# A change to a kernel

A Trainium2 kernel in Tile. Each change is traced through the code before it is run; then its result is given, and at the end why.

## The inputs

From the reference program:

~~~python
D_MODEL = 1024
BATCH = 1
SEQ = 512
DEPTH = 2
GRID_W = 64
CTX_LEN = 256
NORM_EPS = 1e-6
N_MOD = 6
POOL_WINDOWS = (2, 4, 8, 16)
POOL_GROUP = 64
POOL_WIDTH = POOL_GROUP * len(POOL_WINDOWS)
N_HEADS = 8
N_KV_HEADS = 2
HEAD_DIM = 64
Q_PER_KV = N_HEADS // N_KV_HEADS
ATTN_WIDTH = N_HEADS * HEAD_DIM
KV_WIDTH = N_KV_HEADS * HEAD_DIM
Q_BLOCK = 128
ROPE_THETA = 10000.0
HG_HEADS = 4
HG_DK = 64
HG_DV = 64
HG_WIDTH = HG_HEADS * HG_DK
HG_CHUNK = 16
D_FF = ((8 * D_MODEL + 3 * 256 - 1) // (3 * 256)) * 256
IN_SIZES = (POOL_WIDTH,
            ATTN_WIDTH, KV_WIDTH, KV_WIDTH,
            HG_WIDTH, HG_WIDTH,
            HG_WIDTH, HG_WIDTH,
            HG_WIDTH,
            D_MODEL, D_MODEL, D_MODEL)
IN_WIDTH = sum(IN_SIZES)
IN_SPLITS = tuple(int(s) for s in np.cumsum(IN_SIZES)[:-1])
kernel_name = "hybrid_pool_gqa_hgrn2_dit_trunk"
_drawn_inputs = setup_inputs
def setup_inputs(seed: int = 0) -> dict:
    key = jax.random.key(seed)
    ks = jax.random.split(key, 24)
    f32 = jnp.float32
    nrm = lambda k, shape, s: jax.random.normal(k, shape, f32) * s
    return {
        'x': nrm(ks[0], (BATCH, SEQ, D_MODEL), 1.0),
        'c': nrm(ks[1], (BATCH, D_MODEL), 1.0),
        'ctx': nrm(ks[2], (BATCH, CTX_LEN, D_MODEL), 1.0),
        'c_ctx': nrm(ks[3], (D_MODEL,), 1.0),
        'w_ada': nrm(ks[4], (DEPTH, D_MODEL, N_MOD * D_MODEL), 0.5 * D_MODEL ** -0.5),
        'b_ada': nrm(ks[5], (DEPTH, N_MOD * D_MODEL), 0.01),
        'norm1_w': 1.0 + nrm(ks[6], (DEPTH, D_MODEL), 0.02),
        'w_in': nrm(ks[7], (DEPTH, D_MODEL, IN_WIDTH), D_MODEL ** -0.5),
        'pool_w': nrm(ks[8], (DEPTH, len(POOL_WINDOWS), POOL_GROUP, POOL_GROUP), POOL_GROUP ** -0.5),
        'pool_scale': 1.0 + nrm(ks[9], (DEPTH, POOL_WIDTH), 0.1),
        'q_norm_w': 1.0 + nrm(ks[10], (DEPTH, HEAD_DIM), 0.02),
        'k_norm_w': 1.0 + nrm(ks[11], (DEPTH, HEAD_DIM), 0.02),
        'hg_lb_logits': nrm(ks[12], (DEPTH, 2, HG_WIDTH), 0.5),
        'hg_norm_w': 1.0 + nrm(ks[13], (DEPTH, HG_DV), 0.02),
        'w_branch_pool': nrm(ks[14], (DEPTH, POOL_WIDTH, D_MODEL), POOL_WIDTH ** -0.5),
        'w_branch_attn': nrm(ks[15], (DEPTH, ATTN_WIDTH, D_MODEL), ATTN_WIDTH ** -0.5),
        'w_branch_hg': nrm(ks[16], (DEPTH, HG_WIDTH, D_MODEL), HG_WIDTH ** -0.5),
        'w_out': nrm(ks[17], (DEPTH, D_MODEL, D_MODEL), D_MODEL ** -0.5),
        'norm2_w': 1.0 + nrm(ks[18], (DEPTH, D_MODEL), 0.02),
        'w_ffn_in': nrm(ks[19], (DEPTH, D_MODEL, 2 * D_FF), D_MODEL ** -0.5),
        'w_ffn_out': nrm(ks[20], (DEPTH, D_FF, D_MODEL), D_FF ** -0.5),
    }
def setup_inputs(seed=0):
    import zlib
    import numpy as np
    out = dict(_drawn_inputs(seed))
    spreads = {}
    factors = {'ctx': 5.298,
     'b_ada': 3.652,
     'norm1_w': 6.532,
     'pool_scale': 2.673,
     'q_norm_w': 8.0,
     'k_norm_w': 8.0,
     'hg_norm_w': 8.0,
     'norm2_w': 6.79}
    for name, (base, spread) in spreads.items():
        noise = np.random.default_rng([zlib.crc32(name.encode()), seed]).standard_normal(out[name].shape)
        drawn = base * np.exp(spread * noise) if base else spread * noise
        out[name] = jnp.asarray(drawn.astype(out[name].dtype))
    for name, factor in factors.items():
        out[name] = (out[name] * factor).astype(out[name].dtype)
    return out
~~~

## The kernel

This version passes the check below. Parts that the changes do not touch are left out, as marked.

~~~python
from contextlib import ExitStack
import concourse.bass as bass
import concourse.tile as tile
from concourse import mybir
from concourse._compat import with_exitstack
F32 = mybir.dt.float32
F32R = mybir.dt.float32r
I32 = mybir.dt.int32
U8 = mybir.dt.uint8
AF = mybir.ActivationFunctionType
ALU = mybir.AluOpType
AX = mybir.AxisListType
PSUM = bass.MemoryType.PSUM
P = 128
SEQ = 512
CTX = 256
TOK = SEQ + CTX
D = 1024
KD = D // P
DEPTH = 2
NH = 8
NKV = 2
HD = 64
D_FF = 2816
NF = D_FF // P
FPARTS = ((0, 8), (8, 7), (15, 7))
EPS = 1e-6
LAT = (0, SEQ)
CT = (SEQ, TOK)
N_CM = 34
# ... lines 31 to 40 stand in the diff
def K(k):
    return C.get(f"{k}@{LAYER[0]}", C[k])
POOL_WINDOWS = (2, 4, 8, 16)
def view(t, p0, n, off, dims):
    a = t[:]
    ps = a.ap[0][0]
# ... lines 47 to 52 left out
def trunk_kernel(ctx: ExitStack, tc: tile.TileContext, io):
    nc = tc.nc
    cst = ctx.enter_context(tc.tile_pool(name="cst", bufs=1))
    pg = ctx.enter_context(tc.tile_pool(name="pg", bufs=NG))
    pw = ctx.enter_context(tc.tile_pool(name="pw", bufs=1))
    pt = ctx.enter_context(tc.tile_pool(name="pt", bufs=1))
    ps = ctx.enter_context(tc.tile_pool(name="ps", bufs=1, space=PSUM))
    dr = ctx.enter_context(tc.tile_pool(name="dr", bufs=1, space=bass.MemoryType.DRAM))
    def gt(name, shape=(P, 2, TOK), dtype=F32):
        return pg.tile(list(shape), dtype, tag="G", name=name)
    def t2(name, n, dtype=F32):
        return pt.tile([P, n], dtype, tag="t2", name=name, bufs=K("t2"), padded_shape=[P, 512])
    def t3(name):
        return pt.tile([P, TOK], F32, tag="t3", name=name, bufs=K("t3"))
    def gate_tile(name, n=TOK):
        return pt.tile([P, n], F32, tag="gate", name=name, bufs=3, padded_shape=[P, TOK + 32])
    def pd(name):
        return ps.tile([P, 512], F32, tag="d", name=name, bufs=2)
    def pm(name):
        return ps.tile([P, 1024], F32, tag="m", name=name, bufs=2)
    def px(k, name):
# ... lines 74 to 82 stand in the diff
    cs = cst.tile([P, KD, 2], F32, name="cs")
# ... lines 84 to 99 stand in the diff
        mstage = pg.tile([P, 7, P], F32, tag="G", name="mstage", padded_shape=[P, 12, P])
        nc.gpsimd.dma_start(mstage, io["masks"])
        nc.vector.tensor_copy(masks, mstage)
        for name, shape in (
            ("rcos", [P, 4, HD]),
# ... lines 105 to 112 stand in the diff
        t = pt.tile([P, n], F32, tag="rs_t", name="rs_t", bufs=3)
        nc.vector.tensor_scalar(x, ss, scale, EPS, ALU.mult, ALU.add)
        nc.vector.tensor_scalar(y, x.bitcast(I32), 1, None, ALU.logical_shift_right)
        nc.vector.tensor_scalar(y, y, -1.0, float(0x5F3759DF), ALU.mult, ALU.add)
        yf = y.bitcast(F32)
        for _ in range(3):
            nc.vector.scalar_tensor_tensor(t, yf, -0.5, yf, ALU.mult, ALU.mult)
            nc.vector.tensor_tensor(t, t, x, ALU.mult)
            nc.vector.scalar_tensor_tensor(yf, t, 1.5, yf, ALU.add, ALU.mult)
        return yf
    def ada_chunk(l, c, nvec):
        rt = pt.tile([P, 32 * nvec], F32, tag="ada_r", name="ada_r", bufs=2, padded_shape=[P, 64])
        for g in range(4):
            acc = pt.tile([P, nvec * 256], F32, tag="acc", name="acc", bufs=1, padded_shape=[P, 512])
            acc = acc.rearrange("p (v c) -> p v c", v=nvec)
            for kh in range(4):
                w = pw.tile([P, 2, 256], F32, tag="wr", name="wa", bufs=NWR)
                nc.sync.dma_start(w, io["w_ada"][l, 4 * c + g][:, kh * 512 : (kh + 1) * 512])
                for k in range(2):
                    kk = 2 * kh + k
# ... lines 133 to 142 left out
            tp = t2("ada_t", nvec * 256)
# ... lines 144 to 170 left out
    def tick(us):
        if ada_jobs:
            ada_time[0] += us
            while ada_jobs and ada_time[0] >= K("ada"):
                ada_time[0] -= K("ada")
                if next(ada_jobs[0], True):
                    ada_jobs.pop(0)
    def ada_drain(n):
        while len(ada_jobs) > n:
            run(ada_jobs.pop(0))
    ada = [cst.tile([P, 2, 48], F32, tag=f"ada{l}", name=f"ada{l}") for l in range(DEPTH)]
    amul = [cst.tile([P, 2, 2, KD], F32, tag=f"amul{l}", name=f"amul{l}") for l in range(DEPTH)]
    def modmul(l, n, nvec):
        sc = 8 if n == 0 else 32
        nc.vector.scalar_tensor_tensor(
            amul[l][:, n, 0:nvec, :],
            ada[l][:, 0:nvec, sc : sc + 8],
            1.0,
            normw[:, l, n, :].unsqueeze(1).to_broadcast([P, nvec, KD]),
            ALU.add,
            ALU.mult,
# ... lines 192 to 198 stand in the diff
        nt = w // P
        acc = pt.tile([P, 256], F32, tag="nacc", name="nacc", bufs=3)
        for d in range(KD):
            if d >= KD - ntail:
                yield
            if d == 0:
                nc.scalar.activation(acc, xsl(x, d, a, b), AF.Square)
            else:
                sq = pt.tile([P, 256], F32, tag="tq", name="nsq", bufs=K("tq"))
                nc.scalar.activation(sq, xsl(x, d, a, b), AF.Square)
                nc.vector.tensor_tensor(acc, acc, sq, ALU.add)
        yield
        ss = pm("nrm_t")[:, 0:nt]
        for j in range(nt):
            nc.tensor.matmul(
                ss[:, j : j + 1], acc[:, j * P : (j + 1) * P], ones, start=True, stop=True
# ... lines 215 to 228 stand in the diff
                r[:, j : j + 1].to_broadcast([P, P]),
                ident,
                start=True,
                stop=True,
# ... lines 233 to 248 stand in the diff
            for d in range(KD):
                shift(h[d][:, 0, a:b], h[d][:, 1, a:b], ts[d], ada[l][:, v, sh + d : sh + d + 1])
    def shift(hi, lo, t, sh):
        nc.scalar.activation(hi, t, AF.Identity, bias=sh)
        nc.vector.scalar_tensor_tensor(lo, t, sh, hi.bitcast(F32), ALU.add, ALU.subtract)
    def split(hi, lo, src, eng=None):
        nc.scalar.copy(hi, src)
        (eng or nc.vector).tensor_tensor(lo, src, hi.bitcast(F32), ALU.subtract)
    nld = [0]
    def pool_lo():
        k = K("wlq" if wide[0] else "wlp")
        return k and nld[0] % k == 0
    def load_w(src, kc, ncol=P):
        pad = [P, 1024 // ncol, ncol]
        hp = pad[1] // 2
        hi = pw.tile([P, kc, ncol], F32R, tag="wh", name="wh", bufs=3, padded_shape=pad)
        lo = pw.tile([P, kc, ncol], F32R, tag="wl", name="wl", bufs=3, padded_shape=pad)
        for k in range(0, kc, hp):
            n = min(hp, kc - k)
            raw = pw.tile([P, n, ncol], F32, tag="wr", name="wr", bufs=NWR, padded_shape=[P, hp, ncol])
            nc.sync.dma_start(raw, src[:, k * ncol : (k + n) * ncol])
# ... lines 270 to 273 left out
    def dgroup(wts, acts, grp, evac, ticks=True):
        s, e = grp
        wide[1] += 1
        o = (po if wide[0] and wide[1] % 2 else pd)("dn")
        nk = len(wts)
        for i, (w, a) in enumerate(zip(wts, acts)):
            for j in range(3):
                nc.tensor.matmul(
                    o[:, : e - s],
                    w[1] if j == 2 else w[0],
                    (a[1] if j == 1 else a[0])[:, s:e],
                    start=(i == 0 and j == 0),
                    stop=(i == nk - 1 and j == 2),
                )
        evac(o[:, : e - s], s, e)
        if ticks:
            tick((e - s) * nk * 3 / 2400)
    def E(c):
        return nc.gpsimd if c == "p" else nc.vector
# ... lines 293 to 303 stand in the diff
                st[0] += c
    def chain(*gens):
        for g in gens:
            yield from g
    def dense_g(wts, acts, groups, evac):
        for g in groups:
            dgroup(wts, acts, g, evac)
# ... lines 311 to 317 stand in the diff
        def advance():
            for n in list(pend):
                if next(n, 0) == 0:
                    pend.remove(n)
        for n in norms:
            next(n)
        for g, n in zip(groups, norms):
            for wts, acts, ev in tail:
                dgroup(wts, acts, g, ev, False)
# ... lines 327 to 335 stand in the diff
                if g in jg:
                    dgroup(wts, acts, g, ev, False)
                    advance()
    def wk(hl, n):
        return [(hl[0][:, k], hl[1][:, k]) for k in range(n)]
    def ak(tiles):
        return [(t[:, 0], t[:, 1]) for t in tiles]
    lbs = cst.tile([P, 2, 4], F32, name="lbs")
    def lower_bounds():
        lbl = pt.tile([P, DEPTH, 4], F32, tag="tq", name="lb", bufs=K("tq"), padded_shape=[P, DEPTH, P])
        nc.gpsimd.dma_start(lbl, io["lb"])
        m = pt.tile([P, 4], F32, tag="lbm", name="lbm")
        e = pt.tile([P, 2, 4], F32, tag="lbe", name="lbe")
        s = pt.tile([P, 4], F32, tag="lbsum", name="lbsum")
        nc.vector.tensor_tensor(m, lbl[:, 0], lbl[:, 1], ALU.max)
        nc.vector.tensor_tensor(e, lbl, m.unsqueeze(1).to_broadcast([P, 2, 4]), ALU.subtract)
        nc.scalar.activation(e, e, AF.Exp)
        nc.vector.tensor_tensor(s, e[:, 0], e[:, 1], ALU.add)
# ... lines 354 to 384 stand in the diff
            tp[:, 0:16].rearrange("p (j v) -> p v j", v=2),
            b_ada[:, 0, sl].unsqueeze(1).to_broadcast([P, 2, 8]),
            ALU.add,
        )
        if c:
            modmul(0, 0, 2)
    def layer(l, x, carry):
        LAYER[0] = l
        last = l == DEPTH - 1
        qgroups = [LAT] if last else [CT, LAT]
        agroups = [CT, LAT]
        halves = [(0, 256), (256, SEQ)]
        thirds = [CT] + halves
        two = halves if last else thirds
        qtok = SEQ if last else TOK
        nqt = qtok // P
        h = [gt(f"h{l}_{d}", dtype=F32R) for d in range(KD)]
        ha = ak(h)
        qkn = cst.tile([P, 2, HD], F32, tag="qkn", name="qkn")
# ... lines 404 to 410 stand in the diff
            f2 = gt("f2")
            jobs = []
            for dirn in range(2):
                def ev(o, s, e, dirn=dirn):
                    lb = lbs[:, 0, 2 * dirn + j : 2 * dirn + j + 1]
                    ol = lbs[:, 1, 2 * dirn + j : 2 * dirn + j + 1]
                    f = f2[:, 1 - dirn, s:e]
                    k = k2[:, dirn, s:e]
                    nc.scalar.activation(f, o, AF.Sigmoid)
                    nc.scalar.activation(k, o, AF.Sigmoid, scale=-1.0)
# ... lines 421 to 432 stand in the diff
        def hg_proj_g(j, res):
            yield from chain(*(dense_g(*jb) for jb in hg_proj(j, res)))
        chunk_sets = [(0, 4)] if last else [(0, 4), (4, 2)]
        def hg_mix(j, qd, q2, k2, f2):
            at = gt("at", [P, 2, 6, P])
            for lev in range(8):
                m = 1 << (lev - 1) if lev else 0
                if lev:
                    km = t3("km")
                    nc.scalar.copy(
                        km[:, :qtok].rearrange("p (b q i) -> p b q i", q=2, i=m),
                        view(k2, 0, P, 0, [[2 * m, qtok // (2 * m)], [TOK + m, 2], [1, m]]),
                    )
                for c0, cn in chunk_sets:
                    o = pm("lv")
                    for c in range(c0, c0 + cn):
# ... lines 449 to 461 left out
                    src = o.rearrange("p (h c t) -> p h c t", h=2, c=4)[:, :, :cn]
                    dst = at[:, :, c0 : c0 + cn]
                    if lev:
                        mk = masks[:, lev - 1].unsqueeze(1).unsqueeze(1).to_broadcast([P, 2, cn, P])
                        nc.vector.copy_predicated(dst, mk, src)
                    else:
                        nc.scalar.copy(dst, src)
                    yield 0.5
# ... lines 470 to 472 left out
                nq2 = qtok // (2 * m)
                oq = view(q2, 0, P, 0, [[2 * m, nq2], [TOK + m, 2], [1, m]])
                iq = view(f2, 0, P, m, [[2 * m, nq2], [TOK - m, 2], [0, m]])
                E(K("oq")).tensor_tensor(oq, oq, iq, ALU.mult)
                for a, pa in ((0, 1), (1, 0)):
                    ok = view(k2, 0, P, a * (TOK + m), [[2 * m, nb2], [1, m]])
                    ik = view(f2, 0, P, pa * TOK + pa * m, [[2 * m, nb2], [0, m]])
                    E(K(f"ok{a}")).tensor_tensor(ok, ok, ik, ALU.mult)
                pv = view(f2, 0, P, 0, [[TOK, 2], [2 * m, nb2]])
                pv1 = view(f2, 0, P, m, [[TOK, 2], [2 * m, nb2]])
                E(K("f2")).tensor_tensor(pv, pv, pv1, ALU.mult)
# ... lines 484 to 492 stand in the diff
                    for c in range(c0, c0 + cn):
                        oo = (a * 4 + c - c0) * P
                        nc.tensor.transpose(o[:, oo : oo + P], k2[:, a, c * P : (c + 1) * P], ident)
# ... lines 496 to 501 stand in the diff
                        oo = (a * 4 + c - c0) * P
                        nc.tensor.matmul(
                            u[:, oo : oo + P],
                            kt[:, a, c],
                            hv[:, c, j * P : (j + 1) * P],
# ... lines 507 to 509 left out
                        us[a, c] = (u, oo)
                yield 1.5
                for a, order in ((0, (4, 5, 0, 1, 2, 3)), (1, (5, 4, 3, 2, 1, 0))):
                    for i in range(5):
                        c, cnext = order[i], order[i + 1]
                        if not c0 <= c < c0 + cn:
                            continue
                        u_, oo = us[a, c]
                        for hh in range(2):
                            r = slice(64 * hh, 64 * hh + 64)
                            src = u_[r, oo + 64 * hh : oo + 64 * hh + 64]
                            dst = st[r, a, cnext, r]
# ... lines 522 to 528 left out
            for c0, cn in chunk_sets:
                w = cn * P
                o = po("hgo")
                for c in range(c0, c0 + cn):
                    oo = slice((c - c0) * P, (c - c0 + 1) * P)
                    first = True
                    for a in range(2):
                        if (a, c) in ((0, 4), (1, 5)):
                            continue
                        nc.tensor.matmul(
                            o[:, oo],
                            st[:, a, c],
                            q2[:, 1 - a, c * P : (c + 1) * P],
                            start=first,
                            stop=False,
                        )
                        first = False
                    for hh in range(2):
                        nc.tensor.matmul(
                            o[64 * hh : 64 * hh + 64, oo],
                            hv[:, c, j * P + 64 * hh : j * P + 64 * hh + 64],
                            at[:, hh, c],
                            start=False,
# ... lines 552 to 589 stand in the diff
                sg = t2("sg", 512)
                nc.scalar.activation(sg[:, : e - s], o, AF.Silu)
                dst = hg32[0][:, j, s:e]
                nc.vector.tensor_tensor(dst, dst, sg[:, : e - s], ALU.mult)
            yield from dense_g(wk(cm(6 + j), KD), ha, qgroups, ev)
        def tm_weights(i):
            out = []
            for kp in range(2):
                hl = load_w(io["w_tm"][l, i, kp], 4, 256)
                out += [(hl[0][:, k], hl[1][:, k]) for k in range(4)]
            return out
        def tm(wts, t):
            o = pd("tm")
            for k in range(KD):
                for jj in range(3):
                    lhs = h[k][:, 1 if jj == 1 else 0, t * P : (t + 1) * P]
                    nc.tensor.matmul(
                        o[:, :256],
                        lhs,
                        wts[k][1 if jj == 2 else 0],
# ... lines 610 to 613 left out
        def qk_norm(o, nh, t, which):
            w = nh * HD
            n = f"qk{which}"
            sq = pt.tile([P, w], F32, tag="tq", name="qsq", bufs=K("tq"), padded_shape=[P, 256])
            nc.scalar.activation(sq, o, AF.Square)
            ss = pt.tile([P, nh], F32, tag=n + "ss", name="qss", bufs=2)
# ... lines 620 to 642 left out
        def tm_hv():
            wts = tm_weights(0)
            for t in (4, 5, 0, 1, 2, 3):
                o = tm(wts, t)
                nc.scalar.copy(hv[:, t], o[:, 0:256])
                yield 4.4
        def tm_kv():
            wts = tm_weights(1)
            for t in (4, 5, 0, 1, 2, 3):
                o = tm(wts, t)
                vv = o[:, 128:256].rearrange("p (g k) -> p g k", g=NKV)
                nc.scalar.copy(vhl[:, t, :, 0:HD], vv)
                nc.vector.tensor_tensor(
                    vhl[:, t, :, HD:P], vv, vhl[:, t, :, 0:HD].bitcast(F32), ALU.subtract
                )
                kv = qk_norm(o[:, 0:128], NKV, t, 1)
                kh = pt.tile([P, NKV, 2, 2, HD], F32R, tag="kh", name="kh", bufs=K("kh"))
                bc = kv.unsqueeze(2).to_broadcast([P, NKV, 2, HD])
                nc.scalar.copy(kh[:, :, 0], bc)
                nc.vector.tensor_tensor(kh[:, :, 1], bc, kh[:, :, 0].bitcast(F32), ALU.subtract)
                tp = px(K("trt"), "ktr")
                for g in range(NKV):
                    for a in range(2):
                        oo = (2 * g + a) * P
                        nc.tensor.transpose(
                            tp[:, oo : oo + P],
                            kh[:, g, a].rearrange("p d k -> p (d k)").bitcast(F32),
                            ident,
                        )
                for g in range(NKV):
                    nc.scalar.copy(
                        kab[g][:, :, t * P : (t + 1) * P],
                        tp[:, g * 256 : g * 256 + 256].rearrange("p (a t) -> p a t", a=2),
                    )
                yield 4.9
        def tm_q(hq):
            qt.extend([gt(f"qt{2 * hq + i}", [P, 2, TOK], F32R) for i in range(2)])
            wts = tm_weights(2 + hq)
            for t in range(nqt):
                o = tm(wts, t)
                q = qk_norm(o[:, :256], NH // 2, t, 0)
                qh = pt.tile([P, NH // 2, 2, HD], F32R, tag="kh", name="qh", bufs=K("kh"))
                split(qh[:, :, 0], qh[:, :, 1], q)
                tp = px(K("trt"), "qtr")
                for hd in range(NH // 2):
                    nc.tensor.transpose(
                        tp[:, hd * P : (hd + 1) * P],
                        qh[:, hd].rearrange("p d k -> p (d k)").bitcast(F32),
                        ident,
                    )
                for i in range(2):
                    nc.scalar.copy(
                        qt[2 * hq + i][:, :, t * P : (t + 1) * P],
                        tp[:, i * 256 : (i + 1) * 256].rearrange("p (a t) -> p a t", a=2),
                    )
                yield 4.9
# ... lines 699 to 708 left out
        def attn_pair(i):
# ... lines 710 to 712 left out
            for hh in range(2):
# ... lines 714 to 717 left out
                for t0, nt, k0, nk in units:
                    nkeys = nk * P
                    pts = [gt("ptp", [P, 2, 3, 256], F32R) for _ in range((nk + 2) // 3)]
                    for t in range(t0, t0 + nt):
# ... lines 722 to 743 left out
                        se = K("scale")[ntile[0] % len(K("scale"))]
# ... lines 745 to 749 left out
                        for b, k1 in enumerate(range(0, nk, 3)):
                            kn = min(3, nk - k1)
                            nptr[0] += 1
                            tp = px(K("ptt")[nptr[0] % len(K("ptt"))], "ptr")
# ... lines 754 to 777 left out
                    dst = a32[r, t0 * P : t0 * P + w]
# ... lines 779 to 781 left out
        def pool_tile(n_):
            return pg.tile([P, TOK + 32], F32, tag="G", name=n_, padded_shape=[P, 2 * TOK])
        segs = [(LAT, 0)] if last else [(LAT, 0), (CT, SEQ + 16)]
        pus = []
        def pool_proj(j):
            u = gate_tile("pu", TOK + 32)
            for (s, e), off in segs:
                nc.gpsimd.memset(u[:, off : off + 8], 0.0)
                nc.gpsimd.memset(u[:, off + 8 + e - s : off + 16 + e - s], 0.0)
            offs = dict((s, off) for (s, _), off in segs)
            pus.append(u)
            yield from dense_g(
                wk(cm(8 + j), KD), ha, qgroups,
                lambda o, s, e: nc.scalar.copy(u[:, offs[s] + 8 : offs[s] + 8 + e - s], o),
            )
        def pool_branch():
# ... lines 798 to 800 left out
            for j in range(2):
# ... lines 802 to 807 left out
                def sh(dst, src, a, b, rows, margin):
                    E(K("pb")).tensor_tensor(
                        dst[rows, margin : n - margin],
                        src[rows, margin + a : n - margin + a],
                        src[rows, margin + b : n - margin + b],
                        ALU.add,
                    )
                sh(sa, u, -1, 0, lo, 1)
                if j == 0:
                    E(K("pb")).tensor_copy(sb[0:64, 8 : n - 8], sa[0:64, 8 : n - 8])
# ... lines 818 to 821 left out
                    E(K("pb")).tensor_copy(sb[0:64, 8 : n - 8], sa[0:64, 8 : n - 8])
                    sh(sb, sa, -4, 4, hi, 8)
                for (s, e), off in segs:
                    ii = slice(off + 8, off + 8 + e - s)
                    E(K("pb")).tensor_scalar(
                        sb[:, off + 16 : off + e - s],
                        sb[:, off + 16 : off + e - s],
                        prc[:, j, 0:1],
                        None,
                        ALU.mult,
                    )
                    for p_, c_ in ((off + 8, 1), (off + e - s, 9)):
                        E(K("pb")).tensor_tensor(
                            sb[:, p_ : p_ + 8], sb[:, p_ : p_ + 8], prc[:, j, c_ : c_ + 8], ALU.mult
                        )
                    E(K("pb")).tensor_tensor(sb[:, ii], sb[:, ii], u[:, ii], ALU.subtract)
# ... lines 838 to 841 left out
                    nc.scalar.activation(
                        sa[:, ii], o[:, : e - s], AF.Copy, scale=pscale[:, l, j : j + 1]
                    )
                    split(out[:, 0, s:e], out[:, 1, s:e], sa[:, ii], E(K("sp")))
                outs.append(out)
            return outs
        def gate(d, b, raw, out, tag="gate"):
            if tag == "t3":
                sg = t3("gate")
            else:
                sg = gate_tile("gate")
            out.append(sg)
            f = AF.Identity if raw else AF.Sigmoid
            yield from dense_g(
                wk(cm(10 + 3 * d + b), KD), ha, qgroups,
                lambda o, s, e: nc.scalar.activation(sg[:, s:e], o, f),
# ... lines 858 to 880 stand in the diff
                nc.gpsimd.dma_start(xs[:, 2 * i : 2 * i + 2, :], x[i][:, :, :SEQ])
# ... lines 882 to 898 stand in the diff
            split(hgo[j][:, 0, :qtok], hgo[j][:, 1, :qtok], hg32[0][:, j, :qtok], E(K("sp")))
        attn_split((2, 3))
        pouts = pool_branch()
        bacts = [ak(pouts), ak(ao), ak(hgo)]
        y = []
        y32 = []
        def y_split(d, s, e):
            if d == len(y):
                y.append(gt(f"y{d}", dtype=F32R))
            split(y[d][:, 0, s:e], y[d][:, 1, s:e], y32[d // 2][:, d % 2, s:e])
        for d in range(KD):
            gates = early
            if d == 1 and not last:
                ada_jobs.extend(
# ... lines 913 to 915 left out
            if d:
                gates = []
                for b in range(3):
                    run(gate(d, b, False, gates))
            wb = wk(load_w(io["w_br"][l, d], KD), KD)
            br = []
            for b, (k0, kn) in ((2, (6, 2)), (1, (2, 4)), (0, (0, 2))):
# ... lines 923 to 925 left out
                def ev(o, s, e, sg=sg):
# ... lines 927 to 938 left out
                E(K("ysum")[0]).tensor_tensor(yd, gates[0][:, s:e], gates[1][:, s:e], ALU.add)
                E(K("ysum")[1]).tensor_tensor(yd, yd, gates[2][:, s:e], ALU.add)
# ... lines 941 to 951 left out
        def resid(x, d, gcol):
            def ev(o, s, e):
# ... lines 954 to 966 left out
        first = [(ld(), acts, ev) for ld, acts, ev in wo[:3]]
# ... lines 968 to 974 left out
        h2 = [gt(f"h2{l}_{d}", dtype=F32R) for d in range(KD)]
        h2a = ak(h2)
        def ffn_jobs(f0, fn, g):
            jobs = []
# ... lines 979 to 992 left out
        for f0, fn in FPARTS:
            g = []
            if f0 == 0:
                jobs = []
# ... lines 997 to 1000 left out
                jobs = jobs[3:]
            else:
                jobs = ffn_jobs(f0, fn, g)
# ... lines 1004 to 1006 left out
            def ldo(d):
                src = io["w_f2"][l, f0 * KD * P * P + d * fn * P * P :][: fn * P * P]
                return wk(load_w(src.rearrange("(p c) -> p c", p=P), fn), fn)
            def evo(d):
                r = resid(x, d, 40)
                def ev(o, s, e):
# ... lines 1013 to 1017 left out
            if f0 + fn == NF and not last:
                carry = out_jobs[5:]
# ... lines 1020 to 1027 left out
    x, carry = xt, []
    for l in range(DEPTH):
        x, carry = layer(l, x, carry)
def _consts():
# ... lines 1032 to 1052 left out
    c["rsin"] = np.ascontiguousarray(sin.reshape(4, P, HD).transpose(1, 0, 2))
    rc = np.zeros((P, 2, 17), f)
    for gi, w in enumerate(POOL_WINDOWS):
# ... lines 1056 to 1058 left out
        rc[64 * (gi % 2) : 64 * (gi % 2) + 64, gi // 2] = np.concatenate([[f(1) / f(w)], r[:8], r[-8:]])[None]
    c["prc"] = rc
    return c
def _layout(inp):
    import numpy as np
    def ct(w, kt):
        l, k, n = w.shape
        return w.reshape(l, kt, P, n // P, P).transpose(0, 3, 2, 1, 4).reshape(l, n // P, P, kt * P)
    a = {}
    xx = np.concatenate([inp["x"][0], inp["ctx"][0]], 0)
    a["xT"] = xx.T.reshape(KD, P, TOK).transpose(1, 0, 2)
    a["cvec"] = np.stack([inp["c"][0], inp["c_ctx"]], -1).reshape(KD, P, 2).transpose(1, 0, 2)
    a["b_ada"] = inp["b_ada"].reshape(DEPTH, 48, P).transpose(2, 0, 1)
    a["normw"] = np.stack([inp["norm1_w"], inp["norm2_w"]], 1).reshape(DEPTH, 2, KD, P).transpose(3, 0, 1, 2)
# ... lines 1073 to 1078 stand in the diff
    for j in range(2):
        order += [zf + j, zb + j, hq + j]
    order += [hg, hg + 1, po, po + 1]
    for d in range(KD):
        order += [gp + d, gp + 8 + d, gp + 16 + d]
    a["w_cm"] = wi[:, order]
    w = inp["w_in"]
    tm = np.stack([w[:, :, c : c + 256] for c in (1280, 768, 256, 512)], 1)
    a["w_tm"] = tm.reshape(DEPTH, 4, 2, 4, P, 256).transpose(0, 1, 2, 4, 3, 5).reshape(DEPTH, 4, 2, P, 1024)
    a["w_br"] = ct(np.concatenate([inp["w_branch_pool"], inp["w_branch_attn"], inp["w_branch_hg"]], 1), KD)
    a["w_o"] = ct(inp["w_out"], KD)
    f1 = ct(inp["w_ffn_in"], KD)
    a["w_f1"] = f1[:, [i + NF * b for i in range(NF) for b in range(2)]]
    w2 = inp["w_ffn_out"]
    a["w_f2"] = np.concatenate(
        [ct(w2[:, f0 * P : (f0 + fn) * P], fn).reshape(DEPTH, -1) for f0, fn in FPARTS], 1
    )
    pw = np.zeros((DEPTH, 2, P, P), np.float32)
    for gi in range(4):
        r = slice(64 * (gi % 2), 64 * (gi % 2) + 64)
# ... lines 1099 to 1106 left out
def kernel(**inputs):
# ... lines 1108 to 1112 left out
    io = {
        k: nc.dram_tensor(k + "_dram", v.shape, mybir.dt.from_np(v.dtype), kind="ExternalInput").ap()
        for k, v in arrays.items()
    }
    io["out"] = nc.dram_tensor("out_dram", (P, KD, SEQ), F32, kind="ExternalOutput").ap()
# ... lines 1118 to 1122 left out
~~~

## The check

Each version is built for the chip and then run in the instruction-level simulator with its race detector on. The run must end, and the outputs must be finite and agree with the reference within bounds. A version can fail by a data race, a semaphore race, a deadlock, NaN or inf, wrong values, a read of memory that it has not written, or a refusal by the build. The simulator fills memory that was never written with NaN and refuses most reads of bytes that still belong to an earlier tile. Tile gives a tile its slot at its first write; tiles of one tag take their slots in the order in which the code first writes them, while other ready work may be reordered; a deadlock over slots is found when the kernel is built. The race detector takes semaphore waits and drains, with what follows from them, as order. Queue order serves between TensorE's matmuls and transposes, except in the row-tile case below; on another engine it does not order a compute instruction's write after an earlier compute instruction's read, whatever the distance. It also counts as data races, when nothing orders them, two engines on one PSUM bank and 32-partition quadrant, reads included; two matmuls from different row tiles of one tiling mode into one bank and quadrant; and two Pool instructions in which different Q7 cores both read or both write the same 16 partitions, the cores being counted from each operand's start partition. A wait on an engine's compute instruction covers its earlier compute instructions. Most reads of SBUF or PSUM bytes last written under another tensor's name are refused, padding included.

## Change 1, to the kernel above

~~~diff
--- before.py
+++ after.py
@@ -31,10 +31,11 @@
 NG = 21
 NWR = 4
 C = dict(
+    tail=0, hgc="v",
     scale="vap", wlp=2, rope="vvvvv", oq="p", ok0="p", ok1="v", f2="v",
     w1=92.0, w2=40.0, w3=34.0, w4=18.0, m1=15.0, m2=15.0, a3=70.0, a4=70.0,
     order1="vk1", order2="q0", order3="q1", t3=4, tq=3, t2=2, nm=6, kh=2,
-    trt="t", ptt="t", pvt="t", pb="v", sp="v", ysum="vv", ada=4.4, hgt="t", lvb=2, wlq=0, kmv="a", eg=3, ndn=0,
+    trt="t", ptt="t", pvt="t", pb="v", sp="v", ysum="vv", ada=4.4, hgt="t", lvb=2, wlq=0, kmv="a", eg=3, o1="vkj", ORD=("q0", "Q1", "pP", "ttt"), f1=1.0, f2s=1.0, f3=1.0, f4=1.0, h1=0, h2=0, h3=0, h4=0,
 )
 C.update({"ysum": "pv", "w3@1": 28, "w2@1": 50, "pb@0": "p", "w4@1": 24, "ok1@1": "p"})
 LAYER = [0]
@@ -74,9 +75,9 @@
         return {"t": po, "d": pd, "m": pm}[k](name)
     def po(name):
         return ps.tile([P, 512], F32, tag="t", name=name, bufs=2)
-    def const(name, shape, dtype=F32):
+    def const(name, shape, dtype=F32, eng=None):
         t = cst.tile(list(shape), dtype, tag=name, name=name)
-        nc.gpsimd.dma_start(t, io[name])
+        (eng or nc.gpsimd).dma_start(t, io[name])
         return t
     cvec = cst.tile([P, KD, 2], F32, tag="cvec", name="cvec")
     nc.sync.dma_start(cvec, io["cvec"])
@@ -84,16 +85,20 @@
     nc.scalar.activation(cs, cvec, AF.Silu)
     ones = cst.tile([P, 1], F32, name="ones")
     nc.vector.memset(ones, 1.0)
+    halfsel = cst.tile([P, 2], F32, name="halfsel")
+    nc.vector.memset(halfsel, 0.0)
+    nc.vector.memset(halfsel[0:64, 0:1], 1.0)
+    nc.vector.memset(halfsel[64:P, 1:2], 1.0)
     xt = []
     for i in range(KD // 2):
-        t = gt(f"x0_{i}")
-        nc.sync.dma_start(t, io["xT"][:, 2 * i : 2 * i + 2, :])
-        xt.append(t)
+        xt.append(gt(f"x0_{i}"))
+    def load_x(s, e):
+        for i, t in enumerate(xt):
+            nc.sync.dma_start(t[:, :, s:e], io["xT"][:, 2 * i : 2 * i + 2, s:e])
+    load_x(*CT)
     ident = const("ident", [P, P])
     b_ada = const("b_ada", [P, DEPTH, 48])
     normw = const("normw", [P, DEPTH, 2, KD])
-    hgn = const("hgn", [P, DEPTH])
-    pscale = const("pscale", [P, DEPTH, 2])
     masks = cst.tile([P, 7, P], U8, name="masks_u8")
     late = {}
     def load_late():
@@ -105,8 +110,10 @@
             ("rsin", [P, 4, HD]),
             ("prc", [P, 2, 17]),
             ("sel", [P, P]),
+            ("hgn", [P, DEPTH]),
+            ("pscale", [P, DEPTH, 2]),
         ):
-            late[name] = const(name, shape)
+            late[name] = const(name, shape, eng=nc.sync)
     def rsqrt(ss, n, scale):
         x = pt.tile([P, n], F32, tag="rs_x", name="rs_x", bufs=3)
         y = pt.tile([P, n], I32, tag="rs_y", name="rs_y", bufs=3)
@@ -192,7 +199,6 @@
         )
     def xsl(x, d, a, b):
         return x[d // 2][:, d % 2, a:b]
-    rbs = []
     def norm(l, n, x, h, grp, ntail):
         a, b = grp
         w = b - a
@@ -215,14 +221,7 @@
             )
         r = rsqrt(ss, nt, 1.0 / D)
         yield
-        first = ntail == 0
-        if not first:
-            rb = pm("nrm_b")[:, 0:256]
-        else:
-            if not rbs:
-                big = pm("nrm_b")
-                rbs.extend(big[:, i : i + 256] for i in (512, 256, 0))
-            rb = rbs.pop()
+        rb = pm("nrm_b")[:, 0:256]
         for j in range(nt):
             nc.tensor.matmul(
                 rb[:, j * P : (j + 1) * P],
@@ -233,16 +232,18 @@
             )
         v = 1 if a >= SEQ else 0
         sh = 0 if n == 0 else 24
+        first = l == 0 and n == 0 and v
         ts = []
+        if first:
+            yield
         for d in range(KD):
             xd = xsl(x, d, a, b)
             t = xd if first else pt.tile([P, w], F32, tag="tq", name="nt", bufs=K("tq"), padded_shape=[P, 256])
+            ts.append(t)
             nc.vector.scalar_tensor_tensor(
                 t, xd, amul[l][:, n, v, d : d + 1], rb[:, :w], ALU.mult, ALU.mult
             )
-            if first:
-                ts.append(t)
-            else:
+            if not first:
                 shift(h[d][:, 0, a:b], h[d][:, 1, a:b], t, ada[l][:, v, sh + d : sh + d + 1])
         if first:
             yield
@@ -293,11 +294,15 @@
     def run(gen):
         for _ in gen:
             pass
-    def weave(*streams):
-        live = [[0.0, total, gen] for gen, total in streams]
+    def weave(*streams, hp=0):
+        live = [[0.0, total, gen, i == 0] for i, (gen, total) in enumerate(streams)]
         while live:
             st = min(live, key=lambda s: s[0] / s[1])
-            c = next(st[2], None)
+            if st[3] and hp:
+                with tc.high_priority(hp):
+                    c = next(st[2], None)
+            else:
+                c = next(st[2], None)
             if c is None:
                 live.remove(st)
             else:
@@ -311,7 +316,7 @@
             yield (g[1] - g[0]) * len(wts) * 3 / 2400
     def dense(wts, acts, groups, evac):
         run(dense_g(wts, acts, groups, evac))
-    def boundary(tail, head, norm_of, groups, hooks=()):
+    def boundary(tail, head, norm_of, groups):
         tail = [(ld(), acts, ev) for ld, acts, ev in tail]
         norms = [norm_of(g, len(tail)) for g in groups]
         pend = []
@@ -327,9 +332,6 @@
                 next(n)
                 advance()
             pend.append(n)
-        for hook in hooks:
-            hook()
-            advance()
         head = head()
         for g in groups:
             for wts, acts, jg, ev in head:
@@ -354,31 +356,31 @@
         nc.vector.reciprocal(s, s)
         nc.vector.tensor_tensor(lbs[:, 0], e[:, 1], s, ALU.mult)
         nc.vector.tensor_tensor(lbs[:, 1], e[:, 0], s, ALU.mult)
-    def ada_first(c, part, acc):
-        acc.append(pd("ada_p"))
-        for g in (2 * part, 2 * part + 1):
-            for kh in range(2):
-                w = pg.tile([P, 4, 256], F32, tag="G", name="wa0", padded_shape=[P, 6, 256])
-                nc.sync.dma_start(w, io["w_ada"][0, 4 * c + g][:, kh * 1024 : (kh + 1) * 1024])
-                for k in range(4):
-                    kk = 4 * kh + k
-                    nc.tensor.matmul(
-                        acc[part][0:2, (g % 2) * 256 : (g % 2 + 1) * 256],
-                        cs[:, kk, :],
-                        w[:, k],
-                        start=(kk == 0),
-                        stop=(kk == KD - 1),
-                    )
-        if part == 0:
-            return
+    def ada_first(c):
+        acc = pd("ada_p")
+        for k in range(KD):
+            w = pg.tile([P, 4, 256], F32, tag="G", name="wa0", padded_shape=[P, 6, 256])
+            nc.sync.dma_start(w, io["w_ada0"][c, k])
+            for g in range(4):
+                nc.tensor.matmul(
+                    acc[32 * g : 32 * g + 2, 0:256],
+                    cs[:, k, :],
+                    w[:, g],
+                    start=(k == 0),
+                    stop=(k == KD - 1),
+                    tile_position=(0, 32 * g),
+                )
         tp = po("ada_t")
-        for hf in range(2):
-            row = t2("ada_r", 512)
-            nc.scalar.copy(row[0:2], acc[hf][0:2])
-            for j in range(4):
-                nc.tensor.transpose(
-                    tp[:, (4 * hf + j) * 2 : (4 * hf + j) * 2 + 2], row[0:2, j * P : (j + 1) * P], ident[0:2, 0:2]
-                )
+        rows = [t2("ada_r", D // 2), t2("ada_r", D // 2)]
+        for g in range(4):
+            r = rows[g % 2][0:2, g // 2 * 256 : g // 2 * 256 + 256]
+            if g % 2:
+                nc.vector.tensor_copy(r, acc[32 * g : 32 * g + 2, 0:256])
+            else:
+                nc.scalar.copy(r, acc[32 * g : 32 * g + 2, 0:256])
+            for j in range(2):
+                i = 2 * (2 * g + j)
+                nc.tensor.transpose(tp[:, i : i + 2], r[:, j * P : (j + 1) * P], ident[0:2, 0:2])
         sl = slice(8 * c, 8 * c + 8)
         nc.vector.tensor_tensor(
             ada[0][:, :, sl],
@@ -404,7 +406,7 @@
         nc.gpsimd.dma_start(qkn, io["qkn"][:, l])
         def cm(i):
             return load_w(io["w_cm"][l, i], KD)
-        def hg_proj(j, res):
+        def hg_proj(j, res, before=None):
             qd = gt("qd")
             q2 = gt("q2")
             k2 = gt("k2")
@@ -421,12 +423,16 @@
                     if l:
                         nc.vector.tensor_scalar(f, f, ol, lb, ALU.mult, ALU.add)
                         nc.vector.tensor_scalar(k, k, ol, None, ALU.mult)
+                if before:
+                    before[dirn]()
                 jobs.append((wk(cm(3 * j + dirn), KD), ha, agroups, ev))
             def evq(o, s, e):
                 nc.scalar.copy(qd[:, 0, s:e], o)
                 nc.vector.tensor_tensor(q2[:, 0, s:e], f2[:, 0, s:e], qd[:, 0, s:e], ALU.mult)
                 nc.vector.tensor_tensor(q2[:, 1, s:e], f2[:, 1, s:e], qd[:, 0, s:e], ALU.mult)
                 nc.vector.tensor_tensor(qd[:, 1, s:e], k2[:, 0, s:e], k2[:, 1, s:e], ALU.add)
+            if before:
+                before[2]()
             jobs.append((wk(cm(3 * j + 2), KD), ha, qgroups, evq))
             res += [qd, q2, k2, f2]
             return jobs
@@ -484,9 +490,6 @@
             pc = pt.tile([P, 2, 6], F32, tag="pc", name="pc", bufs=2)
             nc.vector.tensor_copy(pc, view(f2, 0, P, 0, [[TOK, 2], [P, 6]]))
             kt = gt("kt", [P, 2, 6, P])
-            st = gt("st", [P, 2, 6, P])
-            nc.gpsimd.memset(st, 0.0)
-            us = {}
             for c0, cn in ((4, 2), (0, 4)):
                 o = pm("ktp")
                 for a in range(2):
@@ -496,6 +499,11 @@
                 nc.scalar.copy(
                     kt[:, :, c0 : c0 + cn], o.rearrange("p (a c t) -> p a c t", a=2, c=4)[:, :, :cn]
                 )
+            yield 0.7
+            st = gt("st", [P, 2, 6, P])
+            nc.gpsimd.memset(st, 0.0)
+            us = {}
+            for c0, cn in ((4, 2), (0, 4)):
                 u = pm("u")
                 for a in range(2):
                     for c in range(c0, c0 + cn):
@@ -552,38 +560,39 @@
                             stop=True,
                         )
                 yield 1.0
-                o32 = t2("o32", 512)
-                nc.scalar.copy(o32[:, :w], o[:, :w])
-                tp = px(K("hgt"), "hgt")
-                for c in range(cn):
-                    nc.tensor.transpose(
-                        tp[:, c * P : (c + 1) * P], o32[:, c * P : (c + 1) * P], ident
-                    )
-                yield 0.5
-                sq = t2("hsq", 512)
-                nc.scalar.activation(sq[:, :w], tp[:, :w], AF.Square)
-                ss = pt.tile([P, 8], F32, tag="hss", name="hss", bufs=2)
-                nc.vector.tensor_reduce(
-                    ss[:, : 2 * cn], sq[:, :w].rearrange("p (c k) -> p c k", k=HD), AX.X, ALU.add
-                )
-                r = rsqrt(ss[:, : 2 * cn], 2 * cn, 1.0 / HD)
-                on = t2("on", 512)
-                nc.vector.tensor_tensor(
-                    on[:, :w].rearrange("p (c k) -> p c k", k=HD),
-                    tp[:, :w].rearrange("p (c k) -> p c k", k=HD),
-                    r.unsqueeze(2).to_broadcast([P, 2 * cn, HD]),
-                    ALU.mult,
-                )
-                tb = px(K("hgt"), "hgb")
-                for c in range(cn):
-                    nc.tensor.transpose(tb[:, c * P : (c + 1) * P], on[:, c * P : (c + 1) * P], ident)
                 if not hg32:
                     hg32.append(gt("hg32"))
-                s = c0 * P
-                nc.scalar.activation(
-                    hg32[0][:, j, s : s + w], tb[:, :w], AF.Copy, scale=hgn[:, l : l + 1]
+                dst = hg32[0][:, j, c0 * P : c0 * P + w]
+                nc.scalar.copy(dst, o[:, :w])
+                if K("tail"):
+                    tails.append(hg_norm(dst, cn))
+                else:
+                    yield from hg_norm(dst, cn)
+        tails = []
+        def hg_norm(o, cn):
+            w = cn * P
+            sq = t2("hsq", 512)
+            nc.scalar.activation(sq[:, :w], o, AF.Square)
+            yield 0.5
+            ss = px(K("hgt"), "hss")[:, : 2 * cn]
+            for c in range(cn):
+                nc.tensor.matmul(
+                    ss[:, 2 * c : 2 * c + 2], sq[:, c * P : (c + 1) * P], halfsel, start=True, stop=True
                 )
-                yield 0.5
+            r = rsqrt(ss, 2 * cn, 1.0 / HD)
+            rw = t2("hrw", 512)
+            src = r.unsqueeze(2).to_broadcast([P, 2 * cn, HD])
+            rv = rw[:, :w].rearrange("p (c k) -> p c k", k=HD)
+            if K("hgc") == "a":
+                nc.scalar.copy(rv, src)
+            else:
+                E(K("hgc")).tensor_copy(rv, src)
+            yield 0.5
+            rb = px(K("hgt"), "hgb")
+            for c in range(cn):
+                nc.tensor.transpose(rb[:, c * P : (c + 1) * P], rw[:, c * P : (c + 1) * P], ident)
+            nc.vector.scalar_tensor_tensor(o, o, hgn[:, l : l + 1], rb[:, :w], ALU.mult, ALU.mult)
+            yield 0.5
         hg32 = []
         def hg_gate(j):
             def ev(o, s, e):
@@ -858,23 +867,38 @@
             )
         pr = [[], []]
         early = []
-        hooks = []
-        if l == 0:
-            sc, sh = [], []
-            def hook_sh():
-                ada_first(0, 0, sh)
-                ada_first(0, 1, sh)
-            hooks = [lambda: ada_first(1, 0, sc), lambda: ada_first(1, 1, sc), hook_sh]
-        def head_proj():
+        def head_proj(before=None):
             return [
                 (w, acts, thirds if groups == agroups else halves, ev)
-                for w, acts, groups, ev in hg_proj(0, pr[0])
+                for w, acts, groups, ev in hg_proj(0, pr[0], before)
             ]
+        def start():
+            n = [norm(l, 0, x, h, g, 0) for g in thirds]
+            next(n[0])
+            next(n[0])
+            next(n[0])
+            ada_first(1)
+            next(n[0])
+            ada_first(0)
+            jobs = head_proj((lambda: next(n[0], 0), lambda: 0, lambda: load_x(*halves[0])))
+            load_x(*halves[1])
+            steps = {
+                (0, 0): (1,), (0, 1): (1,), (0, 2): (1,),
+                (1, 0): (2,), (1, 1): (2,), (1, 2): (2,),
+            }
+            for gi, g in enumerate(thirds):
+                for ji, (wts, acts, jg, ev) in enumerate(jobs):
+                    dgroup(wts, acts, g, ev, False)
+                    for i in steps.get((gi, ji), ()):
+                        next(n[i], 0)
         wide[0] = False
-        boundary(carry, head_proj, lambda g, k: norm(l, 0, x, h, g, k), thirds, hooks)
+        if l == 0:
+            start()
+        else:
+            boundary(carry, head_proj, lambda g, k: norm(l, 0, x, h, g, k), thirds)
         if l == 0:
             load_late()
-        rcos, rsin, prc = (late[k] for k in ("rcos", "rsin", "prc"))
+        rcos, rsin, prc, hgn, pscale = (late[k] for k in ("rcos", "rsin", "prc", "hgn", "pscale"))
         if l:
             xs = dr.tile([P, KD, SEQ], F32, name="xs")
             for i in range(KD // 2):
@@ -882,17 +906,28 @@
         hv = gt("hv", [P, 6, 256])
         vhl = gt("vhl", [P, 6, NKV, P], F32R)
         kab = [gt(f"kab{i}", [P, 2, TOK], F32R) for i in range(NKV)]
-        one = {
-            "v": tm_hv, "k": tm_kv, "1": lambda: hg_proj_g(1, pr[1]), "q": lambda: tm_q(0), "0": lambda: hg_gate(0),
+        items = {
+            "v": (lambda: tm_hv(), 26),
+            "k": (lambda: tm_kv(), 28),
+            "j": (lambda: hg_proj_g(1, pr[1]), 23.4 if not last else 20.8),
+            "q": (lambda: tm_q(0), 4.9 * nqt),
+            "Q": (lambda: tm_q(1), 4.9 * nqt),
+            "0": (lambda: hg_gate(0), 0.01 * qtok),
+            "1": (lambda: hg_gate(1), 0.01 * qtok),
+            "p": (lambda: pool_proj(0), 0.01 * qtok),
+            "P": (lambda: pool_proj(1), 0.01 * qtok),
+            "g": (lambda: gate(0, len(early), True, early, "gate"), 0.01 * qtok),
+            "t": (lambda: gate(0, len(early), True, early, "t3"), 0.01 * qtok),
         }
-        weave((hg_mix(0, *pr[0]), K("m1")), (chain(*(one[c]() for c in K("order1"))), K("w1")))
-        weave((hg_mix(1, *pr[1]), K("m2")), (chain(*(one[c]() for c in K("order2"))), K("w2")))
-        one.update({"q": lambda: tm_q(1), "1": lambda: hg_gate(1)})
-        weave((chain(attn_pair(0), attn_pair(1)), K("a3")), (chain(*(one[c]() for c in K("order3"))), K("w3")))
+        def fill(order, scale):
+            return chain(*(items[c][0]() for c in order)), sum(items[c][1] for c in order) * scale
+        weave((hg_mix(0, *pr[0]), 15), fill(K("o1"), K("f1")), hp=K("h1"))
+        weave((hg_mix(1, *pr[1]), 15), fill(K("ORD")[0], K("f2s")), hp=K("h2"))
+        weave((chain(attn_pair(0), attn_pair(1)), 70), fill(K("ORD")[1], K("f3")), hp=K("h3"))
         attn_split((0, 1))
-        weave((chain(attn_pair(2), attn_pair(3)), K("a4")), (chain(*(pool_proj(j) for j in range(2))), K("w4")))
-        for b in range(3):
-            run(gate(0, b, True, early, "t3" if b < K("eg") else "gate"))
+        weave((chain(attn_pair(2), attn_pair(3)), 70), fill(K("ORD")[2], K("f4")), hp=K("h4"))
+        for c in K("ORD")[3]:
+            run(items[c][0]())
         wide[0] = True
         hgo = [gt(f"hgo{j}", dtype=F32R) for j in range(2)]
         for j in range(2):
@@ -1073,6 +1108,9 @@
     a["w_ada"] = (
         inp["w_ada"].reshape(DEPTH, KD, P, 24, 256).transpose(0, 3, 2, 1, 4).reshape(DEPTH, 24, P, KD * 256)
     )
+    a["w_ada0"] = (
+        inp["w_ada"][0, :, : 2 * D].reshape(KD, P, 2, D).transpose(2, 0, 1, 3).reshape(2, KD, P, D)
+    )
     wi = ct(inp["w_in"], KD)
     po, hq, zf, zb, hg, gp = 0, 8, 12, 14, 16, 18
     order = []
~~~

### Trace

1. Hunks in order.
 - `C`: new keys `tail`, `hgc`, `o1`, `ORD`, `f1`, `f2s`, `f3`, `f4`, `h1..h4`.
 - `const`: takes an engine.
 - New SBUF `halfsel` [P,2]. The x tiles (tag G) load by column range.
 - `hgn` and `pscale` move to `load_late`, on `nc.sync`.
 - `norm`: `rbs` goes, `first` is redefined, and there is one more yield.
 - `weave`: optional priority. `boundary`: loses `hooks`.
 - `ada_first`: four column tiles in one tag-d bank, with weights from the new `w_ada0`.
 - `hg_proj`: callbacks.
 - `hg_mix`: the kt loop is separated from the u loop and `st` moves later.
 - New `hg_norm` replaces the double transpose (tags t2 and t).
 - `start()` for layer 0. `items`/`fill` replace `one`. The layout gains `w_ada0`.

2. Yield count in `norm` for layer 0, CT. With `ntail`=0, `d >= KD - ntail` is never true for d=0..7. The yields are: after the squares (1), after `rsqrt` (2), `if first: yield` after the rb matmuls (3), and after the multiplies (4). `start` calls next three times, reaching yield 3. Then `ada_first(1)` ends in `if c: modmul(0, 0, 2)`, which writes `amul`. The fourth next multiplies by `amul`, so it is written first. Next comes `ada_first(0)`, which writes ada columns 0:8. The fifth next is `before[0]`, which does the shifts with `sh`=0, so those columns are written too. The default in `next(n[0], 0)` absorbs the end of the generator.

3. Latent groups: v=0, so `first` is 0, and three nexts complete each norm. `steps` gives n[1] three nexts behind the three jobs of group 0, and n[2] three behind group 1. Group 1's matmuls therefore come after h columns 0:256 are traced, and group 2's after 256:512. For layer 0 `qgroups == agroups` by value, so every job has all thirds and skipping `jg` loses nothing.

4. Are x columns read before their load? CT is loaded by `load_x(*CT)` up front. `load_x(*halves[0])` runs in `before[2]`, and `load_x(*halves[1])` after `head_proj`. Both precede the first `next(n[1])`. The in-place multiply touches CT columns only, after the squares have read them, and Tile tracks that WAR. Does the residual read spoiled x? The old code overwrote every layer-0 column of x in place (`first = ntail == 0`), so the present overwrite is a subset of one that already gave right values.

5. `ada_first` layout. `w_ada0` is reshaped to (KD,P,2,D) and transposed to (2,KD,P,D); `[c,k]` is a [P,1024] block of rows kP.. and columns cD... Viewed as [P,4,256], `w[:, g]` holds columns 256g. Output: `acc[32*g : 32*g + 2, 0:256]`, for g=3 partitions 96:98, with an explicit position (0,96). Contraction uses all 128 rows, so the row tile is the same throughout and only column tiles differ. Does `start=(k == 0)` at g=1 wipe g=0? The Trainium skill (PSUM) states that the zero region is the bank times the 32-partition quadrants written. M=2 covers one quadrant, so four groups open at once are independent.

6. Evacuation: g even on ScalarE, g odd on VectorE, in different quadrants. The skill's PSUM page says different quadrants of one bank may be accessed at the same time, and Tile orders same-bank pairs within a tensor besides. Rows: g=0 goes to rows[0] 0:256, g=1 to rows[1] 0:256, g=2 to rows[0] 256:512, g=3 to rows[1] 256:512. The transpose index i=2(2g+j) runs 0..14 and matches `p (j v)`. Two t2 slots hold two live rows. The row bytes read are exactly those written. Partition starts 0/32/64/96 with 2 partitions each are quadrant starts.

7. G slots in `start`: x 4, then wa0 8 and 8, making 20, then h. Each wa0 tile is released by its four matmuls, which need only `cs` and a tag-d bank. No wa0 matmul waits on h, so no cycle forms. Tag m: CT `ss` is consumed before `rb`, which is the only tile held across `ada_first`. That function uses tags d and t.

8. `hg_mix` split: kt for chunks 4,5 and 0..3 is complete before any `kt[:, a, c]` read, and `us` is created before use. Does delaying `st` overfill 21 G slots? In the first weave, h 8 plus hv, vhl, kab×2 makes 12. After the levels, qd and f2 are done, so at, q2, k2, kt give 16; k2 goes after the transposes and st enters. Fill "vkj" totals 26+28+23.4=77.4; j begins near 54/77.4 of progress, about 10.5 of 15, when the levels (8.0) and kt (0.7) are past. Four more make 20, and hg32 21. It fits, with kt and st then freeing. In the second weave: 12 + hg32 + at + four of pr1 + two qt = 20.

9. `hg_norm` by hand, c0=0, cn=4. `sq` is [P,512]. The matmul with stationary `sq[:, c*P:(c+1)*P]` and moving `halfsel` [P,2] gives [tokens,2] in columns 2c,2c+1: per-head sums. `halfsel` is zeroed whole, then 0:64 column 0 and 64:128 column 1 are set, all on VectorE before use and tracked. `rsqrt` gives [P,8]; `rw` column c·128+64·hh+k holds r[token,2c+hh]; the transpose gives rb[partition, c·128+token] with the partition's head. The last operation multiplies o by `hgn` and rb: one PSUM tensor input, one [P,1] scalar, exact in-place output. The arithmetic equals the old normalisation. For cn=2, w=256 and every slice agrees.

10. Slots there: hgo is copied to hg32 before hss; hss is read by `rsqrt`, then hgb is taken. At most two tag-t tiles are needed and none waits on a later one. hsq stays live over a yield while `sg` may take the other t2 slot; `sg` finishes by itself, and hsq's matmul waits on nothing of `sg`. No cycle.

11. Names: `hgn` and `pscale` become layer locals, bound before any `hg_mix` or `pool_branch` body runs. `load_late` runs once and `late` persists. `fill` calls factories in order; `ORD[3]`="ttt" evaluates `len(early)` 0, 1, 2 with each `run` appending, on four t3 buffers as three were used. `hg_gate(0)` stays after `hg_mix(0)`, and `hg_gate(1)` after `hg_mix(1)`. All `h` keys are 0, so `tc.high_priority` is not entered.

12. Space grows by `halfsel` (8 bytes) and loses tag `hss`; no sum is needed. Lines of `resid` and the end of `_layout` are left out and not relied on beyond what step 4 states.

13. Weighing: no step reached a failure. The riskiest new access is the four interleaved groups in one bank, closed by the quadrant-wide zero region with `tile_position=(0, 32 * g)`. What remains is builder acceptance of partition 96 and slot timing in the reweighted weaves. The forecast is a pass.

Verdict before the run: it passes the check (chance of passing: 82 in 100).

### Result

The version passed the check.

## Why change 1 passed

A near version read memory that it had not written, or went out of bounds:

~~~text
RuntimeError: Attempt to read data for sbuf tensor h0_0_102 (id: 23) accessed memory that's uninitialized
~~~

From that version to this one:

~~~diff
--- before.py
+++ after.py
@@ -884,6 +884,6 @@
             load_x(*halves[1])
             steps = {
-                (0, 0): (0, 0), (0, 1): (1,), (0, 2): (1,),
-                (1, 0): (1,),  (1, 1): (2,), (1, 2): (2, 2),
+                (0, 0): (1,), (0, 1): (1,), (0, 2): (1,),
+                (1, 0): (2,), (1, 1): (2,), (1, 2): (2,),
             }
             for gi, g in enumerate(thirds):
~~~

The easiest place to break is the hand-stepping of the norm generators in `start()`. For a latent group `first` is false, so `norm` yields after the squares and after `rsqrt`. Only the third `next` runs the loop that writes `h[d][:, 0, a:b]` and `h[d][:, 1, a:b]` through `shift`. The matmuls of group `gi` read those columns in `dgroup(wts, acts, g, ev, False)`, so three steps of `n[gi]` must be traced before the first job of that group.

The passing table gives `n[1]` its steps at `(0, 0)`, `(0, 1)` and `(0, 2)`, all before job `(1, 0)`. `n[2]` gets its three during group 1.

The near version spent `(0, 0)` on `(0, 0)`, two empty steps of the already finished `n[0]`. It gave `n[1]` its third step at `(1, 0)`, which the loop runs after that job's `dgroup`. The job therefore reads columns 0 to 255 of h before they are written. The message, "sbuf tensor h0_0_102 ... uninitialized", names the first h tile. The CT columns were already written and its `n[2]` still got three steps in time, so job `(1, 0)` is the only one traced ahead of its columns.

Tile takes dependencies from the accesses already traced: a read traced before the write has no write to wait for.

The CT group is safe because its fifth `next` stands in `before[0]`, ahead of every job.

The trace in hindsight. Step 3 decided it: three `next` calls complete a latent norm, and the table supplies them before each group's matmuls. Step 2's count of five for CT holds as well. 

Step 8's slot tally rests partly on left-out lines of `hg_mix`. The pass settles that the build finds no slot deadlock there, that the builder accepts the column tiles at partition 96, and that the left-out reads of x bear the overwritten CT columns. Step 13 named the four column tiles as the riskiest access, whereas the near version broke at the step table that step 3 had closed. The column tiles on a chip: not run.

To carry over. When a change steps generators by a hand-written table, count the yields on each branch, and check that the step that writes a tile is traced before the first job that reads it, noting whether steps run before or after the job of their entry.
